# A change to a kernel

A Trainium2 kernel in Tile. Each change is traced through the code before it is run; then its result is given, and at the end why.

## The inputs

From the reference program:

~~~python
D_MODEL = 2048
BATCH = 1
SEQ = 256
DEPTH = 1
DN_HEAD_DIM = 128
DN_HEADS = (D_MODEL // 2) // DN_HEAD_DIM
DN_WIDTH = DN_HEADS * DN_HEAD_DIM
CONV_WIDTH = 4
CHUNK = 64
POOL_WINDOWS = (2, 4, 8, 16)
POOL_GROUPS = len(POOL_WINDOWS)
POOL_WIDTH = D_MODEL - DN_WIDTH
POOL_GROUP_DIM = POOL_WIDTH // POOL_GROUPS
MIX_WIDTH = DN_WIDTH + POOL_WIDTH
IN_COLS = 4 * DN_WIDTH + 2 * DN_HEADS + POOL_WIDTH
N_EXPERTS = 16
N_GROUPS = 4
EXPERTS_PER_GROUP = N_EXPERTS // N_GROUPS
TOP_K = 2
D_EXPERT = 1024
DISPATCH_BLOCK = 128
PLE_DIM = 256
ALPHA = (2.0 * DEPTH) ** 0.25
BETA_INIT = (8.0 * DEPTH) ** -0.25
LN_EPS = 1e-5
RMS_EPS = 1e-6
kernel_name = "hybrid_deltanet_pool_groupmoe_deepnorm"
_drawn_inputs = setup_inputs
def setup_inputs(seed: int = 0) -> dict:
    key = jax.random.key(seed)
    ks = jax.random.split(key, 24)
    f32 = jnp.float32
    nrm = lambda k, shape: jax.random.normal(k, shape, f32)
    dt = jnp.exp(jax.random.uniform(ks[5], (DEPTH, DN_HEADS), f32, math.log(1e-3), math.log(1e-1)))
    return {
        "x": nrm(ks[0], (BATCH, SEQ, D_MODEL)),
        "p": nrm(ks[1], (DEPTH, BATCH, SEQ, PLE_DIM)),
        "w_in": nrm(ks[2], (DEPTH, D_MODEL, IN_COLS)) * D_MODEL ** -0.5,
        "conv_w": nrm(ks[3], (DEPTH, CONV_WIDTH, 3 * DN_WIDTH)) * CONV_WIDTH ** -0.5,
        "a_log": jnp.log(jax.random.uniform(ks[4], (DEPTH, DN_HEADS), f32, 1.0, 16.0)),
        "dt_bias": dt + jnp.log(-jnp.expm1(-dt)),
        "dn_norm_w": 1.0 + 0.02 * nrm(ks[6], (DEPTH, DN_HEAD_DIM)),
        "pool_w": nrm(ks[7], (DEPTH, POOL_GROUPS, POOL_GROUP_DIM, POOL_GROUP_DIM)) * POOL_GROUP_DIM ** -0.5,
        "pool_scale": 1.0 + 0.1 * nrm(ks[8], (DEPTH, POOL_WIDTH)),
        "w_out": nrm(ks[9], (DEPTH, MIX_WIDTH, D_MODEL)) * (MIX_WIDTH ** -0.5 * BETA_INIT),
        "ln1_g": 1.0 + 0.02 * nrm(ks[10], (DEPTH, D_MODEL)),
        "ln1_b": 0.02 * nrm(ks[11], (DEPTH, D_MODEL)),
        "w_router": nrm(ks[12], (D_MODEL, N_EXPERTS)) * D_MODEL ** -0.5,
        "b_router": 0.01 * nrm(ks[13], (N_EXPERTS,)),
        "w_e_gate": nrm(ks[14], (DEPTH, N_EXPERTS, D_MODEL, D_EXPERT)) * D_MODEL ** -0.5,
        "w_e_up": nrm(ks[15], (DEPTH, N_EXPERTS, D_MODEL, D_EXPERT)) * D_MODEL ** -0.5,
        "w_e_down": nrm(ks[16], (DEPTH, N_EXPERTS, D_EXPERT, D_MODEL)) * (D_EXPERT ** -0.5 * BETA_INIT),
        "ln2_g": 1.0 + 0.02 * nrm(ks[17], (DEPTH, D_MODEL)),
        "ln2_b": 0.02 * nrm(ks[18], (DEPTH, D_MODEL)),
        "w_ple_proj": nrm(ks[19], (DEPTH, PLE_DIM, D_MODEL)) * (PLE_DIM ** -0.5 * BETA_INIT),
        "w_ple_gate": nrm(ks[20], (DEPTH, D_MODEL, D_MODEL)) * D_MODEL ** -0.5,
    }
def setup_inputs(seed=0):
    import zlib
    import numpy as np
    out = dict(_drawn_inputs(seed))
    spreads = {}
    factors = {'dn_norm_w': 3.555, 'ln2_g': 2.948, 'ln2_b': 2.963}
    for name, (base, spread) in spreads.items():
        noise = np.random.default_rng([zlib.crc32(name.encode()), seed]).standard_normal(out[name].shape)
        drawn = base * np.exp(spread * noise) if base else spread * noise
        out[name] = __import__('jax').numpy.asarray(drawn.astype(out[name].dtype))
    for name, factor in factors.items():
        out[name] = (out[name] * factor).astype(out[name].dtype)
    return out
~~~

## The kernel

This version passes the check below. Parts that the changes do not touch are left out, as marked.

~~~python
import math
from collections import deque
from itertools import chain
from contextlib import ExitStack
import concourse.bass as bass
import concourse.tile as tile
from concourse import mybir
from concourse.bass import ds
F32 = mybir.dt.float32
F32R = mybir.dt.float32r
I32 = mybir.dt.int32
AF = mybir.ActivationFunctionType
# ... lines 13 to 15 left out
D = 2048
S = 256
NB = S // 128
NE = 16
DE = 1024
PLE = 256
SL = 64
FAR = 4096.0
KC = D // 128
# ... lines 25 to 31 stand in the diff
DA, DS, DU, DT, DV, DW, DR, DN = (6, 8), (12, 10), (3, 3), (4, 4), (6, 2), (3, 3), (4, 4), (14, 8)
DH = 128
NH = 8
CONV = 4
ALPHA = 2.0 ** 0.25
LN_EPS = 1e-5
RMS_EPS = 1e-6
def trunk(tc, x, p, w_in, conv_w, a_log, dt_bias, dn_norm_w, pool_w, pool_scale, w_out,
          ln1_g, ln1_b, w_router, b_router, w_e_gate, w_e_up, w_e_down, ln2_g, ln2_b,
# ... lines 41 to 43 left out
    with es:
        es.enter_context(tc.manual_schedule())
        const = es.enter_context(tc.tile_pool(name="const", bufs=1, side="left"))
        rawH = es.enter_context(tc.tile_pool(name="rawH", bufs=4, side="left"))
# ... lines 48 to 50 left out
        ident = const.tile([128, 128], F32, name="ident")
# ... lines 52 to 57 left out
        nc.gpsimd.affine_select(ident, ones, pattern=[[-1, 128]], base=0, channel_multiplier=1,
# ... lines 59 to 76 left out
        mhalf = const.tile([128, 1], F32, name="mhalf")
# ... lines 78 to 80 left out
        slot = const.tile([128, SL], F32, name="slot")
        nc.gpsimd.iota(slot, pattern=[[1, SL]], base=0, channel_multiplier=0, allow_small_or_imprecise_dtypes=True)
        tri4 = const.tile([128, 4, 4], F32, name="tri4")
# ... lines 84 to 88 left out
        def rsqrt(dst, src):
# ... lines 90 to 92 left out
            nc.gpsimd.tensor_tensor(dst, src, mhalf.to_broadcast([128, n]), op=ALU.pow)
        hlH = head.enter_context(tc.tile_pool(name="hlH", bufs=8, side="left"))
        ypool = head.enter_context(tc.tile_pool(name="ypool", bufs=1, side="left"))
        yh = ypool.tile([128, KC, S], F32R, name="yh")
        yl = ypool.tile([128, KC, S], F32R, name="yl")
# ... lines 98 to 101 left out
        pp = post.enter_context(tc.tile_pool(name="pp", bufs=4, space=PSUM))
# ... lines 103 to 213 left out
        def delta(hg, st):
# ... lines 215 to 315 left out
            for n, b in enumerate(LEVELS):
# ... lines 317 to 331 left out
                pt = psd("pt").rearrange("p (u c) -> p u c", c=64)
# ... lines 333 to 419 left out
            for hp in range(2):
# ... lines 421 to 426 left out
                yy = y[:, 2 * hp:2 * hp + 2]
# ... lines 428 to 468 left out
        bg = deque([gates()])
        evs, pools = deque(), deque()
        def step():
            for q in (evs, pools, bg):
                while q:
                    try:
                        next(q[0])
                        break
                    except StopIteration:
                        q.popleft()
        def conv(kind, hg, h0, ps):
            hp = (h0, h0 + 1)
            cb = {h: {"q": 0, "k": 8, "v": 16}[kind] + 4 * hg + h for h in hp}
            acc = {h: t256("acc") for h in hp}
# ... lines 483 to 530 left out
                w = rawH.tile([128, 4, 256], F32, name="raw", tag="raw")
# ... lines 532 to 539 left out
        raws = deque([lambda: rawH.tile([128, 2, 512], F32, name="raw", tag="raw")])
# ... lines 541 to 551 left out
        def win_srcs():
            for kind, hg in order:
                c = base[kind] + 512 * hg
                for k in range(0, KC, 2):
                    yield w_in[k * 128:(k + 2) * 128, c:c + 512]
        def wout_srcs():
            for cs, ks in wout_order:
                for c in cs:
                    for k in ks:
                        yield w_out[k * 128:(k + 2) * 128, c * 512:(c + 1) * 512]
        wout_order = [((0, 1), (8, 10, 12, 14, 0, 2)), ((0, 1), (4, 6)), ((2,), range(0, KC, 2)), ((3,), range(0, KC, 2))]
        ws = stream(chain(win_srcs(), wout_srcs()))
        ready = deque()
        for n in range(LOOK):
            xload(n)
            xpose(2 * n)
            for _ in range(2):
                ready.append(next(ws))
        for gidx, (kind, hg) in enumerate(order):
            if kind == "q":
                bg.append(delta(hg, st[hg]))
            banks = [pp.tile([128, 2, 256], F32, name="pp", tag="pp") for _ in range(2)]
            for k0 in range(0, KC, 2):
                if gidx == 0:
                    if LOOK + k0 // 2 < 4:
                        xload(LOOK + k0 // 2)
                    if k0 + 2 * LOOK < KC:
                        xpose(k0 + 2 * LOOK)
                hi, lo = ready[0]
                for bk in range(2):
                    nxt = next(ws, None)
                    if nxt:
                        ready.append(nxt)
                    for h in (2 * bk, 2 * bk + 1):
                        hc = slice(h * 128, (h + 1) * 128)
                        o = banks[bk][:, h % 2]
                        for k in range(2):
                            kk = k0 + k
                            first = kk == 0 and h % 2 == 0
                            last = kk == KC - 1
                            for n, (a, b) in enumerate(((hi, xh), (hi, xl), (lo, xh))):
                                nc.tensor.matmul(o, a[:, k, hc], b[:, kk], start=(first and n == 0), stop=(last and n == 2),
                                                 skip_group_check=True)
                        if h % 2 and k0 == KC - 2:
                            evs.append(evac(kind, hg, h - 1, banks[bk]))
                        step()
                ready.popleft()
                ready.popleft()
            if gidx == 0:
                xs = None
        acc = {}
        def wout(c, ks, first, last):
            if first:
                acc[c] = [pp.tile([128, 512], F32, name="pp", tag="pp") for _ in range(NB)]
            for k0 in ks:
                hi, lo = ready[0]
                for k in range(2):
                    nxt = next(ws, None)
                    if nxt:
                        ready.append(nxt)
                    for t in range(NB):
                        ts_ = slice(t * 128, (t + 1) * 128)
                        for n, (a, b) in enumerate(((yh, hi), (yh, lo), (yl, hi))):
                            nc.tensor.matmul(acc[c][t], a[:, k0 + k, ts_], b[:, k], start=(first and k0 == ks[0] and k == 0 and n == 0),
                                             stop=(last and k0 == ks[-1] and k == 1 and n == 2))
                        step()
                ready.popleft()
                ready.popleft()
        for c in (0, 1):
            wout(c, wout_order[0][1], True, False)
# ... lines 622 to 628 stand in the diff
        spool["raw"] = rawH
# ... lines 630 to 635 stand in the diff
            return hl.tile([128, 1040], dtype, name=name, tag="hl")[:, 0:1024]
        def n16(name):
            return const.tile([128, NB, NE], F32, name=name)
        pm_ = post.enter_context(tc.tile_pool(name="pm", bufs=3, space=PSUM))
        plg = post.enter_context(tc.tile_pool(name="plg", bufs=1, space=PSUM))
        def pm():
            return pm_.tile([128, 512], F32, name="pm", tag="pm")
        rw = hl_tile("rw")
        wr, wg1, wb1 = (rw[:, n * 256:(n + 1) * 256].rearrange("p (k e) -> p k e", e=NE) for n in range(3))
        sums = rw[:, 768:800].rearrange("p (a e) -> p a e", e=NE)
        br = rw[:, 800:816]
        cols = hl_tile("cols")
        nc.scalar.dma_start(wr, w_router.rearrange("(k p) e -> p k e", p=128))
        nc.scalar.dma_start(br, b_router[None, :].to_broadcast([128, NE]))
        for n, v in enumerate((ln1_g, ln1_b, ln2_g, ln2_b)):
            nc.scalar.dma_start(cols[n * KC:(n + 1) * KC, 0:128], v.rearrange("(b c) -> b c", c=128))
        for n, v in enumerate((ln1_g, ln1_b)):
# ... lines 653 to 655 left out
        nc.gpsimd.tensor_tensor(below, le, ident, op=ALU.subtract)
        lncol = const.tile([128, 4, KC], F32, name="lncol")
        ln1p = const.tile([128, 2, 2, 8], F32, name="ln1p")
        gw, bw = (const.tile([128, NE], F32, name=n) for n in ("gw", "bw"))
        def router_weights():
# ... lines 661 to 663 left out
            nc.tensor.transpose(ps[:, 0:64], cols[0:64, 0:128], ident[0:64, 0:64])
            for j in range(2):
                nc.tensor.transpose(ps[:, 64 + j * 16:80 + j * 16], cols[0:16, 640 + j:896:2], ident[0:16, 0:16])
            yield
            nc.vector.tensor_copy(lncol.rearrange("p a k -> p (a k)"), ps[:, 0:64])
            nc.vector.tensor_copy(ln1p.rearrange("p j n q -> p (j n q)"), ps[:, 64:96])
            for n, v in enumerate((wg1, wb1)):
                nc.vector.tensor_tensor(v, wr, lncol[:, n, :, None].to_broadcast([128, KC, NE]), op=ALU.mult)
                nc.vector.tensor_reduce(sums[:, n], v.rearrange("p k e -> p e k"), axis=AX.X, op=ALU.add)
# ... lines 673 to 679 left out
            nc.vector.tensor_tensor(bw, ps[:, 16:32], br, op=ALU.add)
# ... lines 681 to 683 left out
        def rows256(w, row):
            return w[row, :].rearrange("(p j) f -> p j f", j=2)
# ... lines 686 to 689 left out
        todo = deque((("rows", w, e * D + q * 256, j), "whole") for e in range(NE) for w in (wg, wu) for q in range(8) for j in range(2))
        loaded = deque()
        def begin(tag):
            n = min(SLOTS[tag][1], len(todo))
            raw, slot_ = slot_tile(tag), [tag, n]
            new = [todo.popleft() for _ in range(n)]
            srcs = [v for v, _ in new]
            parts = [raw[:, i * 1024:(i + 1) * 1024] for i in range(n)]
            if n == 2 and srcs[0][0] == srcs[1][0] == "rows" and srcs[0][1:3] == srcs[1][1:3]:
                load(rows256(srcs[0][1], slice(srcs[0][2], srcs[0][2] + 256)), raw)
            else:
                for v, part in zip(srcs, parts):
# ... lines 702 to 708 stand in the diff
            cs = slice(c * 512, (c + 1) * 512)
            for t in range(NB):
                nc.vector.scalar_tensor_tensor(x1[:, t, cs], xr[:, t], ALPHA, acc[t], op0=ALU.mult, op1=ALU.add)
            for t in range(NB):
                nc.vector.bn_stats(stats[:, t, c], x1[:, t, cs])
            yield
            xT = hl_tile("xT").rearrange("p (t k c) -> p t k c", t=NB, c=128)
            for t in range(NB):
                ps = pm()
                for j in range(4):
                    d = c * 512 + j * 128
                    nc.tensor.transpose(ps[:, j * 128:(j + 1) * 128], x1[:, t, d:d + 128], ident)
                nc.scalar.copy(xT[:, t].rearrange("p k c -> p (k c)"), ps)
# ... lines 722 to 727 left out
        bg.append(router_weights())
        def run(gen):
            for _ in gen:
                pass
        for cs, ks in wout_order[1:]:
            for c in cs:
                xr = slot_tile("pre").rearrange("p (t c) -> p t c", t=NB)
                nc.sync.dma_start(xr, x[:, c * 512:(c + 1) * 512].rearrange("(t p) c -> p t c", p=128))
                for k0 in ks:
                    wout(c, (k0,), c > 1 and k0 == ks[0], k0 == ks[-1])
                    if (c == 2 and k0 % 4 == 2 or c == 3) and len(loaded) < 2 * RING:
# ... lines 739 to 751 stand in the diff
        def layer_stats(tag):
            mv = const.tile([128, NB, 2], F32, name="mv" + tag)
            rs = const.tile([128, NB], F32, name="rs" + tag)
            for t in range(NB):
                nc.vector.bn_aggr(mv[:, t], stats[:, t])
            nc.vector.tensor_scalar(rs, mv[:, :, 1], LN_EPS, None, op0=ALU.add)
# ... lines 758 to 760 left out
        def busy(n):
            ps = pm()
            for _ in range(n):
                nc.tensor.matmul(ps, ident, rw[:, 0:512], start=True, stop=True)
        busy(B0)
        nmr = const.tile([128, NB], F32, name="nmr")
        nc.vector.scalar_tensor_tensor(nmr, mv[:, :, 0], -1.0, rs, op0=ALU.mult, op1=ALU.mult)
        def standardise(c):
            for t in range(NB):
                v = x1[:, t, c * 512:(c + 1) * 512]
                nc.scalar.activation(v, v, AF.Identity, bias=nmr[:, t:t + 1], scale=rs[:, t:t + 1])
        standardise(0)
        pr, sel, w4, gate, M, posx = (n16(n) for n in ("pr", "sel", "w4", "gate", "M", "posx"))
        c2 = [const.tile([128, NB], F32, name=f"c2{i}") for i in range(3)]
        q4 = [cols[:, n:n + 128].rearrange("p (n i j) -> p n i j", i=4, j=4) for n in (384, 512)]
        g4 = [const.tile([128, 8], F32, name=f"g4{i}") for i in range(2)]
        bc = lambda a, n: a[:, :, None].to_broadcast([128, NB, n])
        for t in range(NB):
            nc.vector.scalar_tensor_tensor(pr[:, t], gw, mv[:, t, 0:1], pL[:, t], op0=ALU.mult, op1=ALU.subtract)
        nc.vector.tensor_scalar(c2[0], rs, -1.0, None, op0=ALU.mult)
        for t in range(NB):
            nc.vector.scalar_tensor_tensor(pr[:, t], pr[:, t], c2[0][:, t:t + 1], bw, op0=ALU.mult, op1=ALU.add)
        nc.vector.tensor_reduce(c2[0], pr, axis=AX.X, op=ALU.max)
        nc.vector.tensor_tensor(pr, pr, bc(c2[0], NE), op=ALU.subtract)
        nc.scalar.activation(pr, pr, AF.Exp)
        for c in range(1, 4):
            standardise(c)
        def ranks(dst, v, n):
            a, b = q4[0][:, 0:n], q4[1][:, 0:n]
            vj = v[:, :, None, :].to_broadcast([128, n, 4, 4])
            vi = v[:, :, :, None].to_broadcast([128, n, 4, 4])
            nc.vector.tensor_tensor(a, vj, vi, op=ALU.is_equal)
            nc.vector.tensor_tensor(b, vj, vi, op=ALU.is_gt)
            nc.vector.tensor_tensor(a, a, tri4[:, None].to_broadcast([128, n, 4, 4]), op=ALU.mult)
            nc.vector.tensor_add(a, a, b)
            nc.vector.tensor_reduce(dst, a, axis=AX.X, op=ALU.add)
        g44 = lambda a: a.rearrange("p t (g i) -> p (t g) i", i=4)
        ranks(g44(sel), g44(pr), 8)
        nc.vector.tensor_scalar(sel, sel, 1.5, None, op0=ALU.is_lt)
        nc.vector.tensor_mul(w4, pr, sel)
        nc.vector.tensor_reduce(g4[0], g44(w4), axis=AX.X, op=ALU.add)
        ranks(g4[1].rearrange("p (t g) -> p t g", g=4), g4[0].rearrange("p (t g) -> p t g", g=4), NB)
        nc.vector.tensor_scalar(g4[1], g4[1], 0.5, None, op0=ALU.is_lt)
        gb = g4[1][:, :, None].to_broadcast([128, 8, 4])
        nc.vector.tensor_tensor(g44(M), g44(sel), gb, op=ALU.mult)
        ps = pm().rearrange("p (a e) -> p a e", e=NE)
        nc.tensor.matmul(ps[:, 0], below, M[:, 0], start=True, stop=True)
        nc.tensor.matmul(ps[:, 1], all1, M[:, 0], start=True, stop=False)
        nc.tensor.matmul(ps[:, 1], below, M[:, 1], start=False, stop=True)
        nc.tensor.matmul(ps[:, 2], all1, M[:, 0], start=True, stop=False)
        nc.tensor.matmul(ps[:, 2], all1, M[:, 1], start=False, stop=True)
# ... lines 812 to 823 stand in the diff
            nc.vector.tensor_mul(w4, pr, M)
            nc.vector.tensor_reduce(c2[0], w4, axis=AX.X, op=ALU.add)
            nc.vector.reciprocal(c2[1], c2[0])
            nc.vector.tensor_tensor(gate, w4, bc(c2[1], NE), op=ALU.mult)
        nbk = const.tile([128, NE], F32, name="nbk")
        cnt = const.tile([128, NE], F32, name="cnt")
        ntot = const.tile([128, 1], F32, name="ntot")
        ntoti = const.tile([128, 1], I32, name="ntoti")
        head.close()
        keep = es.enter_context(tc.tile_pool(name="keep", bufs=1, side="left"))
        r0 = keep.tile([128, NB, D], F32, name="r0")
        evac = es.enter_context(tc.tile_pool(name="evac", bufs=6, side="right"))
        def keep_tile(name, dtype=F32):
            return keep.tile([128, 1040], dtype, name=name, tag="X", bufs=4)
        def x_tiles():
            return [keep_tile("X")[:, 0:1024].rearrange("p (k s) -> p k s", s=128) for _ in range(2)]
# ... lines 840 to 845 stand in the diff
            eng.tensor_tensor(lo, raw, hi, op=ALU.subtract)
            return hi, lo
        def onehot(q):
            P = keep.tile([128, NB, 2, SL], F32, name="P", tag="P", bufs=2)
            for t in range(NB):
                nc.vector.tensor_tensor(P[:, t], slot[:, None, :].to_broadcast([128, 2, SL]),
                                        posx[:, t, 2 * q:2 * q + 2, None].to_broadcast([128, 2, SL]), op=ALU.is_equal)
            return P
        P0 = onehot(0)
# ... lines 855 to 857 left out
        psum = es.enter_context(tc.tile_pool(name="psum", bufs=4, space=PSUM))
        def pa():
            return psum.tile([128, 512], F32, name="pa", tag="pa")
        def pt():
            return psum.tile([128, 512], F32, name="pt", tag="pt")
# ... lines 863 to 869 stand in the diff
                for t in range(NB):
                    for a, v in enumerate(HALVES):
                        nc.tensor.matmul(ps[v], P[:, t, a], x1[:, t, c * 512:(c + 1) * 512], start=(t == 0), stop=(t == NB - 1))
                return ps
            def pairs(c, ps):
                v = xg[c // 2][:, c % 2 * 512:(c % 2 + 1) * 512].rearrange("p (q j r) -> p q j r", q=2, j=2)
                (nc.vector.tensor_copy if c % 2 else nc.scalar.copy)(v, ps.rearrange("p (q r j) -> p q j r", q=2, j=2))
            def turned(c):
                ps = pt()
                for i in range(4):
                    d = c % 2 * 512 + i * 128
                    nc.tensor.transpose(ps[:, i * 128:(i + 1) * 128], xg[c // 2][:, d:d + 128], ident)
                return ps
# ... lines 883 to 897 stand in the diff
            for c in range(1, 4):
                was = pick(c)
                yield
                pairs(c, was)
                now = turned(c - 1)
                yield
                put(c - 1, now)
                was = now = None
            yield
            now = turned(3)
            yield
            put(3, now)
        def gu_evac(acc, raws, tile=evac_tile):
            raw = tile()
            yield
            nc.scalar.copy(raw, acc)
            yield
            yield
            raws.append(raw)
        def hs_tile():
            if len(HS) % 2 == 0:
                pair.append(slot_tile(hs_tag(len(HS) // 2)))
            return pair[-1][:, len(HS) % 2 * 512:(len(HS) % 2 + 1) * 512]
        def hs_tag(pr):
            return "raw" if pr < 4 else "pre"
        HS, pair = [], []
        def hidden(raws, out, tile=hs_tile, temp=evac_tile):
            tr = []
            yield
            for raw in raws:
                ps = pt()
                for f in range(4):
                    nc.tensor.transpose(ps[:, f * 128:(f + 1) * 128], raw[:, f * 128:(f + 1) * 128], ident)
# ... lines 931 to 934 left out
            nc.scalar.activation(h, tr[0], AF.Tanh, scale=0.5)
            yield
            yield
            nc.vector.scalar_tensor_tensor(h, h, 1.0, tr[0], op0=ALU.add, op1=ALU.mult)
            hs = tile()
            nc.vector.tensor_mul(hs, h, tr[1])
            yield
            yield
            yield
            out.append(hs.rearrange("p (f a s) -> p a f s", a=2, s=SL))
        def gu_matmuls(acc, X, kk, w):
# ... lines 946 to 961 stand in the diff
        s1 = [const.tile([128, NB], F32, name=f"s1{i}") for i in range(4)]
        ei = const.tile([128, 1], I32, name="ei")
        gv = const.tile([128, 1], F32, name="gv")
# ... lines 965 to 971 stand in the diff
                nc.gpsimd.affine_select(tri[:, 0], tri[:, 0], pattern=[[1, NE], [-1, NE]], base=0, channel_multiplier=0,
                                        compare_op=ALU.is_gt, fill=0.0)
                nc.vector.tensor_tensor(tri[:, 1], nbk[:, None, :].to_broadcast([128, NE, NE]), tri[:, 0], op=ALU.mult)
                first, ind, v16, own = sm
                sum_(first, tri[:, 1])
                nc.vector.tensor_add(v16, first, nbk)
                nc.vector.tensor_scalar(ind, first, icnt, None, op0=ALU.is_le)
                nc.vector.tensor_scalar(v16, v16, icnt, None, op0=ALU.is_gt)
                nc.vector.tensor_mul(ind, ind, v16)
                nc.vector.tensor_mul(v16, ind, slot[:, 0:NE])
                sum_(s1[0][:, 0:1], v16)
                nc.vector.tensor_copy(ei, s1[0][:, 0:1])
                nc.vector.tensor_mul(v16, ind, first)
                sum_(s1[0][:, 0:1], v16)
                nc.vector.tensor_sub(s1[1][:, 0:1], icnt, s1[0][:, 0:1])
                nc.vector.tensor_scalar(s1[1][:, 0:1], s1[1][:, 0:1], float(SL), float(SL), op0=ALU.mult, op1=ALU.add)
# ... lines 988 to 993 left out
                Pv = misc[:, 512:512 + NB * SL].rearrange("p (t s) -> p t s", s=SL)
                for t in range(NB):
                    nc.vector.tensor_scalar(Pv[:, t], slot, s1[2][:, t:t + 1], None, op0=ALU.is_equal)
                e = nc.sync.value_load(ei[0:1, 0:1], min_val=0, max_val=NE - 1)
                Xv = hl_tile("Xv").rearrange("p (k s) -> p k s", s=SL)
# ... lines 999 to 1008 stand in the diff
                for v in HALVES:
                    nc.scalar.activation(gv[v], ps[0:SL, 0:1], AF.Copy, scale=0.5)
                raws, hv = [], []
                for w in (wg, wu):
                    acc = pa()
                    for kk in range(KC):
                        src = rows256(w, ds(e * D + kk // 2 * 256, 256))[:, kk % 2:kk % 2 + 1]
                        gu_matmuls(acc, lambda kk: Xv[:, kk], kk, load(src, hl_tile("raw")))
                    run(gu_evac(acc, raws))
                Xv = acc = None
                run(hidden(raws, hv, lambda: hl_tile("hv")[:, 0:512]))
                raws = None
                ps = pt()
                for t in range(NB):
                    nc.tensor.transpose(ps[0:SL, t * 128:(t + 1) * 128], Pv[:, t], ident)
                Cv = hl_tile("Cv", F32R)[:, 0:S]
                nc.scalar.copy(Cv[0:SL], ps[0:SL, 0:S])
                nc.scalar.copy(Cv[SL:128], ps[0:SL, 0:S])
                for c in range(4):
                    cs = slice(c * 512, (c + 1) * 512)
                    Y = pa()
                    for f0 in range(0, 8, 2):
                        src = wd[ds(e * DE + f0 * 128, 256), cs].rearrange("(k p) c -> p k c", p=128)
                        w = load(src, hl_tile("raw"))
                        for i, v in enumerate(HALVES):
                            f = f0 + i
                            nc.tensor.matmul(Y[v], hv[0][:, f // 4, f % 4], w[:, i * 512:(i + 1) * 512], start=(f0 == 0), stop=(f0 == 6))
                    yy = hl_tile("yy", F32R).rearrange("p (n c) -> p n c", n=2)
                    nc.scalar.activation(yy[:, 0], Y, AF.Copy, scale=gv)
                    nc.vector.scalar_tensor_tensor(yy[:, 1], Y, gv, yy[:, 0], op0=ALU.mult, op1=ALU.subtract)
                    for t in range(NB):
                        ps = pt()
                        for n in range(2):
                            nc.tensor.matmul(ps, Cv[:, t * 128:(t + 1) * 128], yy[:, n], start=(n == 0), stop=(n == 1))
                        nc.vector.tensor_add(r0[:, t, cs], r0[:, t, cs], ps)
                nc.vector.tensor_scalar(icnt, icnt, 1.0, None, op0=ALU.add)
                misc = tri = Pv = Xv = raws = hv = acc = Cv = Y = yy = ps = None
        def cols_src(w, r0_, rn, c0, cn):
            return w[r0_:r0_ + rn, c0:c0 + cn].rearrange("(k p) c -> p k c", p=128)
        CH = [(0, 512), (512, 512), (1024, 512), (1536, 256), (1792, 256)]
        LAST = len(CH) - 1
        FINE = 2
        EMB = {32 * 9 + 12: (0, 1), 32 * 11 + 12: (2, 3)}
        left = len(todo)
        plain, todo = todo, deque()
        for i, v in enumerate(plain, NE * 2 * KC - left):
            for n in EMB.get(i, ()):
                todo.append((("cols", cols_src(w_ple_proj, 0, PLE, n * 512, 512)), "split"))
            todo.append(v)
        at = {}
        def spread(n, first, last):
            return [first + i * (last - first) // max(n - 1, 1) for i in range(n)]
        for c, (c0, w) in enumerate(CH):
            npc = w // 128
            total = NE * npc
            plan = {}
            if c:
                p0, pw_ = CH[c - 1]
                per = 1024 // pw_
                if c > FINE:
                    for n, i in enumerate(GATES if c == LAST else spread(KC // per, *GSP)):
                        plan.setdefault(i, []).append(("gate", n * per, cols_src(w_ple_gate, p0, pw_, n * per * 128, per * 128)))
                else:
                    for cb, i in enumerate(spread(KC, *GHP)):
# ... lines 1073 to 1077 left out
                    plan.setdefault(KEEP[n], []).append(("keep", n, cols_src(w_ple_gate, c0, w, n * 512, 512)))
            at[c] = plan
            for i in range(total):
                for what, _, src in plan.get(i, ()):
                    if src is not None:
                        todo.append((("cols", src), what if what in ("hold", "keep") else "split"))
# ... lines 1084 to 1091 stand in the diff
                return
# ... lines 1093 to 1111 stand in the diff
                raw, tag, kind = loaded.popleft()
                if kind == "hold":
                    held[kind].append((raw, tag))
                    raw = None
                    continue
                if kind == "keep":
                    hi, lo = late_pair()
                    nc.scalar.copy(hi, raw)
# ... lines 1120 to 1133 left out
        ready = deque()
        def take():
            nxt = next(sp, None)
            if nxt:
                ready.append(nxt)
# ... lines 1139 to 1144 stand in the diff
            raw, tag = next_piece()
            use(*args, raw)
            freed(tag)
        def combine_cols(q, bank):
            P = onehot(q)
# ... lines 1150 to 1152 left out
            for a, v in enumerate(HALVES):
                for t in range(NB):
                    nc.tensor.matmul(pg[v, q:q + 1], P[:, t, a], gate[:, t, 2 * q + a:2 * q + a + 1], start=(t == 0), stop=(t == NB - 1))
            pg = None
            ps = pt()
            for t in range(NB):
                nc.tensor.transpose(ps[:, t * 128:(t + 1) * 128], P[:, t].rearrange("p n s -> p (n s)"), ident)
            for _ in range(3):
                yield
            nc.scalar.activation(gs[:, q:q + 1], bank[0][:, q:q + 1], AF.Copy, scale=0.5)
            nc.scalar.copy(C[:, q], ps[:, 0:S])
            if q == NE // 2 - 1:
                bank.clear()
            yield
        ends, gq = deque(), deque()
        def estep(q):
            if q:
                try:
                    next(q[0])
                except StopIteration:
                    q.popleft()
# ... lines 1174 to 1176 left out
        def embed_in():
            raw = slot_tile("pre")
# ... lines 1179 to 1181 left out
            ps = pt()
            for k in range(2):
                for t in range(NB):
                    nc.tensor.transpose(ps[:, k * S + t * 128:k * S + (t + 1) * 128], raw[:, t * PLE + k * 128:t * PLE + (k + 1) * 128], ident)
# ... lines 1186 to 1188 left out
            v = slot_tile("pre", F32R)
            nc.scalar.copy(v[:, 0:512], ps)
            nc.vector.tensor_sub(v[:, 512:1024], ps, v[:, 0:512])
            pT.extend((v[:, 0:512], v[:, 512:1024]))
            freed(["pre", 1])
        def embed_out(dst, ps):
            yield
            nc.scalar.copy(dst, ps)
        def embed(n, w):
            for t in range(NB):
                if n == 0:
                    PP[t] = slot_tile("ring")
                ps = pt()
# ... lines 1202 to 1204 left out
                                         start=(k == 0 and i == 0), stop=(k == 1 and i == 2))
                ends.append(embed_out(PP[t][:, n * 512:(n + 1) * 512], ps))
                ps = None
            if n == 3:
                pT.clear()
# ... lines 1210 to 1231 stand in the diff
                C = C[:, 0:2048].rearrange("p (e s) -> p e s", s=S)
                P0 = None
                bank = [pt()]
                ends.append(chain(*(combine_cols(q, bank) for q in range(NE // 2))))
            own = lambda kk, X=X, v=HALVES[e % 2]: X[kk // 8][:, kk % 8, v]
            raws = []
# ... lines 1238 to 1243 stand in the diff
                    step()
                    estep(ends)
                bg.append(gu_evac(acc, raws))
            bg.append(hidden(raws, HS))
        X = own = None
        done = [-1, -1]
        pR, rT = {}, {}
        g2, b2 = lncol[:, 2], lncol[:, 3]
        stats2 = const.tile([128, NB, LAST + 1, 6], F32, name="stats2")
        def combine(c, e, Y):
            w = CH[c][1]
            yy = [evac_tile(F32R)[:, 0:w] for _ in range(2)]
            nc.scalar.activation(yy[0], Y, AF.Copy, scale=gs[:, e:e + 1])
            yield
            nc.vector.scalar_tensor_tensor(yy[1], Y, gs[:, e:e + 1], yy[0], op0=ALU.mult, op1=ALU.subtract)
            done[0] = c * (NE // 2) + e
            Y = None
            for _ in range(CY):
                yield
            if e == 0:
                if w == 512:
                    pR[c] = [pt() for _ in range(NB)]
                else:
                    ps = pt()
                    pR[c] = [ps[:, t * w:(t + 1) * w] for t in range(NB)]
                    ps = None
            for t in range(NB):
                for n in range(2):
                    nc.tensor.matmul(pR[c][t], C[:, e, t * 128:(t + 1) * 128], yy[n], start=(e == 0 and n == 0 and (t == 0 or w == 512)),
                                     stop=(e == NE // 2 - 1 and n == 1), skip_group_check=True)
            if e == NE // 2 - 1:
                yield
                cs = slice(CH[c][0], CH[c][0] + w)
                for t in range(NB):
                    nc.vector.tensor_add(r0[:, t, cs], r0[:, t, cs], pR[c][t])
                del pR[c]
                ends.append(chunk_end(c))
        def rt_tile(dtype):
            return hl.tile([128, 1040], dtype, name="rT", tag="hl")[:, 0:4 * (S + 2)].rearrange("p (k s) -> p k s", k=4)
        def chunk_end(c):
# ... lines 1284 to 1287 left out
            elif kn == 4:
# ... lines 1289 to 1297 left out
            for t in range(NB):
                nc.vector.bn_stats(stats2[:, t, c], r0[:, t, c0:c0 + w])
            yield
            for k0 in range(0, kn, 2):
                yield
                ps = pt()
                for k in range(2):
                    for t in range(NB):
                        d = c0 + (k0 + k) * 128
                        nc.tensor.transpose(ps[:, k * S + t * 128:k * S + (t + 1) * 128], r0[:, t, d:d + 128], ident)
                yield
                for k in range(2):
                    kk = c0 // 128 + k0 + k
                    v = ps[:, k * S:(k + 1) * S]
                    nc.scalar.activation(rT[c][0][:, k0 + k, 0:S], v, AF.Copy, scale=g2[:, kk:kk + 1])
                    if c >= FINE:
                        nc.vector.scalar_tensor_tensor(rT[c][1][:, k0 + k, 0:S], v, g2[:, kk:kk + 1], rT[c][0][:, k0 + k, 0:S],
# ... lines 1315 to 1321 left out
        def scale_row(c):
            c0, w = CH[c]
            gc = hl_tile("gc")[:, 0:w].rearrange("p (k j) -> p k j", j=128)
# ... lines 1325 to 1330 left out
            gc = None
# ... lines 1332 to 1396 left out
        for _ in range(4):
            step()
        for c, (c0, w) in enumerate(CH):
            npc = w // 128
            wait = deque()
            def item(what, n):
# ... lines 1403 to 1413 left out
                elif what == "gate":
                    g = next_piece()[0]
                    wait.extend((n + j, g) for j in range(per))
            def waiting():
                n, g = wait.popleft()
# ... lines 1419 to 1421 left out
            for e in range(NE // 2):
                while c * (NE // 2) + e - 2 > done[0]:
                    step()
                Y = pa()[:, 0:w]
# ... lines 1426 to 1448 left out
                Y = None
# ... lines 1450 to 1470 left out
        def mean_gate(n, t):
            cs = slice(n % 2 * 512, (n % 2 + 1) * 512)
# ... lines 1473 to 1514 left out
        for _ in range(2):
# ... lines 1516 to 1532 left out
        ps = pt()
# ... lines 1534 to 1537 left out
        ps = None
# ... lines 1539 to 1569 left out
~~~

## The check

Each version is built for the chip and then run in the instruction-level simulator with its race detector on. The run must end, and the outputs must be finite and agree with the reference within bounds. A version can fail by a data race, a semaphore race, a deadlock, NaN or inf, wrong values, a read of memory that it has not written, or a refusal by the build. The simulator fills memory that was never written with NaN and refuses most reads of bytes that still belong to an earlier tile. Tile gives a tile its slot at its first write; tiles of one tag take their slots in the order in which the code first writes them, while other ready work may be reordered; a deadlock over slots is found when the kernel is built. The race detector takes semaphore waits and drains, with what follows from them, as order. Queue order serves between TensorE's matmuls and transposes, except in the row-tile case below; on another engine it does not order a compute instruction's write after an earlier compute instruction's read, whatever the distance. It also counts as data races, when nothing orders them, two engines on one PSUM bank and 32-partition quadrant, reads included; two matmuls from different row tiles of one tiling mode into one bank and quadrant; and two Pool instructions in which different Q7 cores both read or both write the same 16 partitions, the cores being counted from each operand's start partition. A wait on an engine's compute instruction covers its earlier compute instructions. Most reads of SBUF or PSUM bytes last written under another tensor's name are refused, padding included.

## Change 1, to the kernel above

~~~diff
--- before.py
+++ after.py
@@ -25,7 +25,7 @@
 LOOK = 3
 LOOKP = 2
 B0, B1 = 5, 1
-RING, HTS, HLN, OVER = 5, 3, 8, 2
+RING, HTS, HLN = 5, 3, 8
 SW, ADDV = 6, (7,)
 GATES, KEEP, GSP, GHP, CR, CE, CY, GY = (9, 13, 15, 18), (22, 24, 26, 28), (8, 30), (11, 60), 24, 26, 2, 0
 G0, G1 = 14, 15
@@ -622,7 +622,7 @@
         while evs or pools or bg:
             step()
         mix.close()
-        SLOTS = {"ring": (RING, 2), "ht": (HTS, 2), "pre": (6, 1), "raw": (4, 1)}
+        SLOTS = {"ring": (RING, 2), "ht": (HTS, 2), "pre": (6, 1), "raw": (4, 1), "hl": (HLN, 1), "X": (4, 1)}
         tok = es.enter_context(tc.tile_pool(name="tok", bufs=1, side="right"))
         hl = es.enter_context(tc.tile_pool(name="hl", bufs=HLN, side="right"))
         spool = {n: es.enter_context(tc.tile_pool(name=n, bufs=SLOTS[n][0], side="right")) for n in ("ring", "pre")}
@@ -630,6 +630,10 @@
         x1 = tok.tile([128, NB, D], F32, name="x1", tag="x1")
         def slot_tile(tag, dtype=F32):
             bufs, n = SLOTS[tag]
+            if tag == "hl":
+                return hl_tile("lent", dtype)
+            if tag == "X":
+                return keep_tile("lent", dtype)[:, 0:1024]
             return spool[tag].tile([128, 1024 * n], dtype, name=tag, tag=tag, bufs=bufs)
         raws.append(lambda: slot_tile("pre").rearrange("p (k c) -> p k c", k=2))
         def hl_tile(name, dtype=F32):
@@ -702,7 +706,6 @@
                     load(rows256(v[1], slice(v[2], v[2] + 256))[:, v[3]:v[3] + 1] if v[0] == "rows" else v[1], part)
             for part, (_, kind) in zip(parts, new):
                 loaded.append((part, slot_, kind))
-        row4 = {}
         stats = const.tile([128, NB, 4, 6], F32, name="stats")
         pL = plg.tile([128, NB, NE], F32, name="pL")
         def mixed(c, xr, acc):
@@ -739,13 +742,8 @@
                         begin("ring")
                 bg.append(mixed(c, xr, acc.pop(c)))
                 xr = None
-                if c == 1:
-                    for n, v in (("g", ln1_g), ("b", ln1_b)):
-                        for h in range(2):
-                            row4[n, h] = hl_tile("row")
-                            nc.scalar.dma_start(row4[n, h], v[None, h * 1024:(h + 1) * 1024].to_broadcast([128, 1024]))
-        for tag in ("raw", "pre"):
-            for _ in range(SLOTS[tag][0]):
+        for tag, n in (("raw", 4), ("pre", 6), ("hl", 2)):
+            for _ in range(n):
                 begin(tag)
         while bg:
             step()
@@ -812,12 +810,13 @@
         busy(B1)
         nc.vector.tensor_scalar(posx, M, -FAR, FAR, op0=ALU.mult, op1=ALU.add)
         nc.vector.tensor_tensor(posx, posx, ps[:, 0:2], op=ALU.add)
-        def choice():
+        def beyond():
             nc.vector.tensor_scalar(nbk, cnt, float(SL), None, op0=ALU.is_gt)
             for n in range(2, S // SL):
                 nc.vector.scalar_tensor_tensor(nbk, cnt, float(n * SL), nbk, op0=ALU.is_gt, op1=ALU.add)
             nc.vector.tensor_reduce(ntot, nbk, axis=AX.X, op=ALU.add)
             nc.vector.tensor_copy(ntoti, ntot)
+        def choice():
             nc.vector.tensor_reduce(c2[1], pr, axis=AX.X, op=ALU.add)
             nc.vector.reciprocal(c2[2], c2[1])
             nc.vector.tensor_tensor(pr, pr, bc(c2[2], NE), op=ALU.mult)
@@ -840,6 +839,9 @@
         spool["ht"] = keep
         for _ in range(HTS):
             begin("ht")
+        for _ in range(2):
+            begin("X")
+        nc.gpsimd.memset(r0, 0.0)
         def split(raw, tile=hl_tile, eng=nc.vector):
             hi, lo = tile("hi", F32R), tile("lo", F32R)
             nc.scalar.copy(hi, raw)
@@ -863,7 +865,27 @@
         def evac_tile(dtype=F32):
             return evac.tile([128, 512], dtype, name="evac", tag="evac")
         HALVES = (slice(0, SL), slice(SL, 128))
-        def gather(P, X, raw=False):
+        def scaled_in(v, ps, k, n, eng):
+            for i in range(n):
+                g, b = (ln1p[:, (k + i) % 2, a, (k + i) // 2:(k + i) // 2 + 1] for a in range(2))
+                if eng is nc.vector:
+                    nc.vector.tensor_scalar(v[:, i], ps[:, i], g, b, op0=ALU.mult, op1=ALU.add)
+                else:
+                    nc.scalar.activation(v[:, i], ps[:, i], AF.Identity, bias=b, scale=g)
+        def channels(t, k):
+            d = k // 2 * 256 + k % 2
+            return x1[:, t, d:d + 256 - k % 2:2]
+        def gather0(P, X):
+            for c in range(4):
+                ps = pt().rearrange("p (k s) -> p k s", s=128)
+                for i in range(4):
+                    for t in range(NB):
+                        nc.tensor.matmul(ps[:, i], channels(t, 4 * c + i), P[:, t].rearrange("p n s -> p (n s)"),
+                                         start=(t == 0), stop=(t == NB - 1))
+                scaled_in(X[c // 2][:, c % 2 * 4:c % 2 * 4 + 4], ps, 4 * c, 4, nc.vector if c % 2 else nc.scalar)
+                ps = None
+                yield
+        def gather(P, X):
             xg = [hl_tile("xg") for _ in range(2)]
             def pick(c):
                 ps = pt()
@@ -883,15 +905,7 @@
             def put(c, ps):
                 v = X[c // 2][:, c % 2 * 4:c % 2 * 4 + 4]
                 ps = ps.rearrange("p (k s) -> p k s", s=128)
-                if not raw:
-                    (nc.vector.tensor_copy if c % 2 else nc.scalar.copy)(v, ps)
-                    return
-                for i in range(4):
-                    g, b = (ln1p[:, i % 2, n, 2 * c + i // 2:2 * c + i // 2 + 1] for n in range(2))
-                    if c % 2:
-                        nc.vector.tensor_scalar(v[:, i], ps[:, i], g, b, op0=ALU.mult, op1=ALU.add)
-                    else:
-                        nc.scalar.activation(v[:, i], ps[:, i], AF.Identity, bias=b, scale=g)
+                scaled_in(v, ps, 4 * c, 4, nc.vector if c % 2 else nc.scalar)
             was, now = pick(0), None
             yield
             pairs(0, was)
@@ -946,16 +960,35 @@
             for h, v in enumerate(HALVES):
                 nc.tensor.matmul(acc[v], X(kk), w[:, h * 512:(h + 1) * 512], start=(kk == 0), stop=(kk == KC - 1))
         gs = const.tile([128, NE // 2], F32, name="gs")
+        beyond()
         Xs = [x_tiles()]
-        run(gather(P0, Xs[0], True))
-        choice()
-        for t in range(NB):
-            for h in range(2):
-                v = x1[:, t, h * 1024:(h + 1) * 1024]
-                nc.vector.tensor_tensor(v, v, row4["g", h], op=ALU.mult)
-                nc.vector.tensor_tensor(v, v, row4["b", h], op=ALU.add)
-                nc.scalar.mul(r0[:, t, h * 1024:(h + 1) * 1024], v, ALPHA)
-        row4 = None
+        first = gather0(P0, Xs[0])
+        for _ in range(2):
+            next(first)
+        lna = const.tile([128, 2, KC], F32, name="lna")
+        def residual():
+            nc.vector.tensor_scalar(lna, lncol[:, 0:2], ALPHA, None, op0=ALU.mult)
+            for c in range(4):
+                cs = slice(c * 512, (c + 1) * 512)
+                for a in range(2):
+                    gc = hl_tile("gc")[:, 0:512].rearrange("p (k j) -> p k j", j=128)
+                    nc.gpsimd.tensor_copy(gc, lna[:, a, 4 * c:4 * c + 4, None].to_broadcast([128, 4, 128]))
+                    for _ in range(3):
+                        yield
+                    ps = pt()
+                    for k in range(4):
+                        nc.tensor.transpose(ps[:, k * 128:(k + 1) * 128], gc[:, k], ident)
+                    gc = None
+                    yield
+                    for t in range(NB):
+                        v = ps
+                        if a == 0:
+                            v = evac_tile()
+                            nc.vector.tensor_tensor(v, x1[:, t, cs], ps, op=ALU.mult)
+                        nc.vector.tensor_add(r0[:, t, cs], r0[:, t, cs], v)
+                        v = None
+                        yield
+                    ps = None
         icnt = const.tile([128, 1], F32, name="icnt")
         nc.gpsimd.memset(icnt, 0.0)
         sm = [v[:, 0] for v in (pr, sel, w4, M)]
@@ -965,7 +998,7 @@
         sum_ = lambda o, v: nc.vector.tensor_reduce(o, v, axis=AX.X, op=ALU.add)
         def overflow():
             trips = nc.values_load(ntoti[0:1, 0:1], min_val=0, max_val=(2 * S - 1) // (SL + 1))
-            with tc.For_i(0, trips, 1):
+            with tc.If(trips > 0, preferred_fallthrough_block=False), tc.For_i(0, trips, 1):
                 misc = hl_tile("misc")
                 tri = misc[:, 0:512].rearrange("p (n i j) -> p n i j", i=NE, j=NE)
                 nc.gpsimd.memset(tri[:, 0], 1.0)
@@ -999,10 +1032,9 @@
                 for c in range(2):
                     ps = pt().rearrange("p (j s) -> p j s", s=SL)
                     for i in range(8):
-                        d = c * 1024 + i // 2 * 256 + i % 2
                         for t in range(NB):
-                            nc.tensor.matmul(ps[:, i], x1[:, t, d:d + 256 - i % 2:2], Pv[:, t], start=(t == 0), stop=(t == NB - 1))
-                    nc.scalar.copy(Xv[:, c * 8:c * 8 + 8], ps)
+                            nc.tensor.matmul(ps[:, i], channels(t, 8 * c + i), Pv[:, t], start=(t == 0), stop=(t == NB - 1))
+                    scaled_in(Xv[:, c * 8:c * 8 + 8], ps, 8 * c, 8, nc.scalar)
                 ps = pt()
                 for t in range(NB):
                     nc.tensor.matmul(ps[0:SL, 0:1], Pv[:, t], s1[3][:, t:t + 1], start=(t == 0), stop=(t == NB - 1))
@@ -1084,8 +1116,17 @@
                 n = 1024 // w * 128
                 e, q = i // (2 * npc) * 2 + i % 2, i % (2 * npc) // 2
                 todo.append((("cols", cols_src(wd, e * DE + q * n, n, c0, w)), "whole"))
-        spare = deque()
-        owed = []
+        spare = {1: deque(), 2: deque()}
+        owed = ["X"] * 2
+        def lend():
+            while todo:
+                if spare[2]:
+                    begin(spare[2].popleft())
+                elif len(spare[1]) > 1:
+                    for _ in range(2):
+                        begin(spare[1].popleft())
+                else:
+                    return
         def freed(slot_):
             slot_[1] -= 1
             if slot_[1]:
@@ -1093,19 +1134,18 @@
             if slot_[0] in owed:
                 owed.remove(slot_[0])
             else:
-                spare.append(slot_[0])
-                while todo and spare:
-                    begin(spare.popleft())
+                spare[SLOTS[slot_[0]][1]].append(slot_[0])
+                lend()
         held = {k: deque() for k in ("hold", "keep")}
         late = deque()
         def late_tile(dtype=F32):
-            return slot_tile((late or spare).popleft(), dtype)[:, 0:1024]
+            return slot_tile((late or spare[1] or spare[2]).popleft(), dtype)[:, 0:1024]
         def late_pair():
             if late2:
                 return late2.pop(0), late2.pop(0)
             if len(late) > 1:
                 return late_tile(F32R), late_tile(F32R)
-            v = slot_tile(spare.popleft(), F32R)
+            v = slot_tile(spare[2].popleft(), F32R)
             return v[:, 0:1024], v[:, 1024:2048]
         def pieces():
             while loaded:
@@ -1139,6 +1179,8 @@
         def next_piece():
             take()
             return ready.popleft()
+        choice()
+        overflow()
         for _ in range(LOOKP):
             take()
         def with_piece(use, *args):
@@ -1210,22 +1252,20 @@
                 freed(["pre", 1])
         for e in range(NE):
             pr = e // 2
-            if e == OVER:
-                while bg:
-                    step()
-                overflow()
+            if e == 1:
+                ends.append(residual())
             if e == 7:
                 owed.extend(["pre"] * 2)
             if e == 8:
-                owed.extend(["ring"] * 2)
+                owed.extend(["ring"] * 2 + ["hl"] * 2)
                 ends.append(embed_in())
             if e % 2 == 0:
                 X = Xs[pr]
                 owed.append(hs_tag(pr))
-                if e + 2 < NE:
-                    P0 = onehot(pr + 1)
-                    Xs.append(x_tiles())
-                    bg.append(gather(P0, Xs[-1]))
+            elif e + 1 < NE:
+                P0 = onehot(pr + 1)
+                Xs.append(x_tiles())
+                bg.append(gather(P0, Xs[-1]))
             if e == NE - 1:
                 C = tok.tile([128, 4096], F32R, name="C", tag="x1")
                 late2 = [C[:, 2048 + n * 1024:3072 + n * 1024] for n in range(2)]
@@ -1238,6 +1278,8 @@
             for m in range(2):
                 acc = pa()
                 for kk in range(KC):
+                    if e == m == 0 and kk in (0, 4):
+                        next(first)
                     for n in EMB.get(32 * e + KC * m + kk, ()):
                         embed(n, next_piece()[0])
                     with_piece(gu_matmuls, acc, own, kk)
~~~

### Trace

**Step 1: the hunks.**
1. `OVER` goes; `SLOTS` gains `"hl": (HLN, 1)` and `"X": (4, 1)`. `slot_tile` lends tiles of tags `hl` (8 slots) and `X` (4 slots).
2. `row4`, its four `hl` tiles and its DMAs go. Two `hl` pieces are begun after raw and pre, and two `X` pieces after ht. Pool zeroes `r0`.
3. `choice` is split into `beyond` and `choice`.
4. `scaled_in`, `channels` and `gather0` are new. Every `gather` now applies ln1 gain and bias on evacuation, and `x1` stays standardised.
5. `residual` builds `r0 += ALPHA*(g*x1+b)`, using `lna`, `gc` (hl), one `pt`, and `evac`.
6. `overflow` is wrapped in `tc.If`, scales `Xv`, and moves ahead of the expert loop.
7. `spare` is split by slot width; `lend` is new; `owed` starts with two `X`.
8. Gathers are queued at odd `e`; the last two quarters of `gather0` run at `kk` 0 and 4 of expert 0.

**Step 2: piece order and the lent X slots.** Do the lent X slots block `Xs[1]`? Full ring fills give 10 pieces, raw 4, pre 6, hl 2, ht 6, X 2: 30 pieces. `todo` starts with 32 pieces for expert 0 (2 weights, 8 q, 2 j), so the X pieces are numbers 28 and 29, consumed within expert 0. `owed = ["X"] * 2` keeps them from being lent again. `Xs[0]` has the other two slots, and `Xs[1]` is first written in expert 1. `Xs[2]`, at e=3, takes the slots of `Xs[0]`, last read at e=1. No cycle.

**Step 3: the lent hl slots.** Two of eight stay lent until `owed.extend(["ring"] * 2 + ["hl"] * 2)` at e=8. Overflow needs misc, Xv, raw, then hv, Cv, raw, yy; misc, hv, Cv, a raw and yy make five at a time, and six remain if `rw` and `cols` are free. Are they? Their last printed reads are at or before `busy(B1)`, which is earlier. Whether the names must die too: `Xs` keeps every pair in its list, eight pairs on four slots, in the version that passes, so a held Python name does not hold a slot there. The same fact answers whether the suspended generator `first`, which is never exhausted, pins `P0` in its two slots. In experts 1 to 8 the load is 2 lent, 2 `xg` and one or two `gc`: six. The split pieces that take `hi`/`lo` begin at index `32 * 9 + 12` = 300, about 44 pieces after e=8 begins, when most or all lent hl pieces are consumed.

**Step 4: pairing in `lend`.** Could the second `begin(spare[1].popleft())` find `todo` empty and lose a slot? Each begin path removes two pieces: ring and ht take 2, and one-wide slots go in pairs. The initial counts 4, 6, 2, 2 are even. The printed lists are even too: 512 rows, 4 embed, 8 and 4 gate pieces, 64 or 32 down pieces. The hold plan is partly left out. The row pairs j=0,1 therefore stay aligned. `late_pair` pops only `spare[2]`, whose tiles are 2048 wide, as `v[:, 1024:2048]` requires.

**Step 5: `gather0`.** Calls: two before the loop write X[0] (c=0,1); `kk` 0 and 4 write X[1] (c=2,3). `own` reads `X[kk // 8]`: X[0] for kk 0 to 7, X[1] from 8. Each write precedes its read in the code. Each bank has four groups, every one finished (t=0,1) before the next `start`. The PSUM page of the Trainium skill says `first_mm` clears bits and not data, so finished groups survive.

Indices: k=15 gives d=7*256+1 and the stop d+255, so 128 elements. `ln1p[:, (k+i)%2, a, (k+i)//2]` has q up to 7 of 8. The transpose `cols[0:16, 640 + j:896:2]` gives feature q*256+2p+j, the same as `channels`. The fill of those columns is in left-out lines, but the previous version used `ln1p` in the same layout.

**Step 6: deadline of the later gathers.** Queued at odd e, a gather has about 32 `step()` calls instead of 64. Ahead of it in `bg` stand one `gu_evac` (3 yields) and `hidden` (6 printed yields plus those in lines 931 to 934, likely a few per raw). The gather itself has 9 yields and ends on its tenth step. That sum is about 25 of 32. The first `gu_evac` of the odd expert is appended behind it at the half. X[0] must be ready at kk=0 of the next expert; the whole gather is done by then. The margin is thin, and rests partly on the left-out yields.

**Step 7: `choice`, `overflow`, names.** `choice()` reads `pr`, `M`, `w4` and runs before `overflow()`, which uses `sm` views of pr, sel, w4, M as scratch; `gate` is not in `sm`. The loop's `pr = e // 2` rebinds the name only later. `ntoti` is written by `beyond()` before `values_load`. `overflow`'s own `first` is local. `posx` served later `onehot` calls after overflow before, and still does.

**Step 8: value of `r0`.** Memset zero, then overflow adds, then residual adds: the sum commutes. `lncol[p, a, k]` is feature k*128+p; `gc[p,k,j]` repeats it, and its transpose puts it at column k*128+p in every row. a=0 adds x1*ps, a=1 adds ps: ALPHA*(g*x1+b). Each DVE operation has at most one PSUM input, and Pool touches only SBUF. Residual takes 6 yields per (c,a), 48 in all, from e=1, and ends in expert 2; `chunk_end` comes much later and `C` replaces `x1` only at e=15.

In the later gathers empty slots now hold b instead of 0, but their gates and their `C` entries come from one-hot products and are zero, and the values are finite.

**Step 9: PSUM slots.** `pt` has four. Gather holds at most two, hidden two for `tr`, residual one; gather and hidden share the serial queue `bg`, so three at most among these. Evac has six: two raws, h and the residual's v fit.

**Step 10: space and guards.** `lna` adds 128 bytes per partition; pool sizes are otherwise unchanged. In overflow, `with tc.If(...), tc.For_i(...)` encloses tiles first written and last read inside. In-flight lent DMAs lie outside; Tile keeps their waits, as it did when the loop stood at e=2.

**Step 11: weighing.** No certain fault was found. The riskiest new access is the read of `Xs[pr+1]` at the start of an even expert, closed by the 32 `step()` calls against about 25 needed; next is hl pressure, closed by `owed` at e=8. A residual risk is a slot deadlock through lines not printed. The forecast is a pass.

Verdict before the run: it passes the check (chance of passing: 77 in 100).

### Result

The version deadlocked.

~~~text
DeadlockException: Deadlock detected!
Tile misc_5022 (needed by I-5009, BassTileConditionalBlock from kernel.py::1001) is waiting for a slot of tag 'hl' of pool 'hl' (bufs=8); only 2 of that tag's slots are held (by lent_4815, lent_4817), but this control-flow block can't start until as many are free as its body uses.
If the tiles on a line above must be live at the same time, raise bufs= for their tag or give some of them another tag.
  line 1608, in kernel: with tile.TileContext(nc) as tc:
~~~

## Trying a fix

The message names the conditional block, made by the new `tc.If` in `overflow`: its first `hl` tile, `misc_5022`, needs as many free slots as the body uses. The tag has 8; `lent_4815` and `lent_4817` hold 2, so the body needs more than the 6 left. Counting five tiles live at once missed this whole-block condition. The change's `("hl", 2)` begins both pieces before `overflow()`, but only `with_piece` in expert 0, after the block, reads and frees them. The block waits for readers that stand behind it. One repair is to leave no `hl` slot lent across the block. Beginning the two pieces just after `overflow()` does so and keeps the lending. The lent `X` tiles can stay, since the body uses no `X`.

~~~diff
--- before.py
+++ after.py
@@ -743,5 +743,5 @@
                 bg.append(mixed(c, xr, acc.pop(c)))
                 xr = None
-        for tag, n in (("raw", 4), ("pre", 6), ("hl", 2)):
+        for tag, n in (("raw", 4), ("pre", 6)):
             for _ in range(n):
                 begin(tag)
@@ -1182,4 +1182,6 @@
         choice()
         overflow()
+        for _ in range(2):
+            begin("hl")
         for _ in range(LOOKP):
             take()
~~~

The message lists only the two lent tiles as holders, so all 8 slots can be free when the block starts. The pieces still leave `todo` and enter `loaded` in one order: ht and X now take the pieces before hl, all counts stay even, and the first 30 pieces still belong to expert 0. The rebuilt `todo` is what `begin` reads. What remains is a later shortage of `hl` or `pt` slots that this message hid, partly in left-out lines; a pass is likelier. Chance of passing: 77 in 100.

The patched version passed the check.

The run confirms that the block can start once the two `hl` pieces are begun after `overflow()`. It does not show how many of the 8 slots the body uses, and the patched version was not run on a chip. The patch cures the fault for the check. It gives up only the early start of these two loads, ahead of the block; the lending stays. The message shows only that two lent slots are too many with `bufs=8`.

## Why change 1 failed

The deciding rule comes from the message: a control-flow block starts only when each tag has as many slots free as the tiles first written in its whole body use. Under `tc.manual_schedule()`, slots lent before the block count against it if the matmuls that read them are traced after it.

In the first kernel no `hl` slot was lent, and `while bg: step()` emptied that queue before `overflow()`.

On a chip. The build stops while the instructions are being ordered, so no program exists and nothing reaches a chip.

The trace in hindsight. Step 3 went to the right place and closed it wrongly: "misc, hv, Cv, a raw and yy make five at a time, and six remain". It counted tiles live at one moment, as if the body took slots one by one like straight-line code. Tile schedules everything inside an `If` as a discrete unit, and by the message the whole demand falls due at the start.

The message puts the demand higher than that count: with six slots free the block could not start, so its body uses more than six.

The check before the run was to set that demand against lent slots whose only readers, the matmuls called by `use(*args, raw)`, are traced after `overflow()`. Step 3's appeal to `owed` at e=8 concerns relending and could not help here. Step 10 considered only the waits of the lent DMAs, not their slots. Step 11 named `hl` pressure second and called it closed by `owed`.

To carry over. When a conditional or loop block moves ahead of the readers of preloaded tiles, check that its tags have, without the slots those tiles hold, as many free as the tiles first written in the whole body use. A count of tiles live at one point does not show that.
